# A change to a kernel

A Trainium2 kernel in Tile. Each change is traced through the code before it is run; then its result is given, and at the end why.

## The inputs

From the reference program:

~~~python
D_MODEL = 1024
BATCH = 1
SEQ = 512
DEPTH = 2
CHUNK = 64
N_META = 16
N_HEADS_A = 8
HEAD_DIM = 64
D_A = N_HEADS_A * HEAD_DIM
N_IDX_HEADS = 8
IDX_DIM = HEAD_DIM
TOPK_MAX = 256
POOL_WINDOWS = (2, 4, 8, 16)
N_POOL_GROUPS = len(POOL_WINDOWS)
D_B = D_MODEL // 2
POOL_GROUP_DIM = D_B // N_POOL_GROUPS
Q_BLOCK = 128
ROPE_THETA = 10000.0
EPS = 1e-6
NEG_INF = -1e30
IN_WIDTHS = (D_A, HEAD_DIM, HEAD_DIM, D_A, D_B, D_B, N_IDX_HEADS * IDX_DIM, IDX_DIM, N_IDX_HEADS, 2 * D_MODEL)
D_IN = sum(IN_WIDTHS)
kernel_name = 'hybrid_dsa_pool_gated_block'
_drawn_inputs = setup_inputs
def setup_inputs(seed: int = 0) -> dict:
    key = jax.random.key(seed)
    ks = jax.random.split(key, 12)
    def nrm(k, shape, scale):
        return scale * jax.random.normal(k, shape, jnp.float32)
    return {
        'x': nrm(ks[0], (BATCH, SEQ, D_MODEL), 1.0),
        'meta_tokens': nrm(ks[1], (N_META, D_MODEL), 1.0),
        'norm_gain': 1.0 + nrm(ks[2], (DEPTH, D_MODEL), 0.05),
        'w_in': nrm(ks[3], (DEPTH, D_MODEL, D_IN), D_MODEL ** -0.5),
        'q_norm_gain': 1.0 + nrm(ks[4], (DEPTH, HEAD_DIM), 0.05),
        'k_norm_gain': 1.0 + nrm(ks[5], (DEPTH, HEAD_DIM), 0.05),
        'pool_w': nrm(ks[6], (DEPTH, N_POOL_GROUPS, POOL_GROUP_DIM, POOL_GROUP_DIM), POOL_GROUP_DIM ** -0.5),
        'pool_b': nrm(ks[7], (DEPTH, D_B), 0.02),
        'pool_scale': 1.0 + nrm(ks[8], (DEPTH, D_B), 0.1),
        'w_branch_a': nrm(ks[9], (DEPTH, D_A, D_MODEL), D_A ** -0.5),
        'w_branch_b': nrm(ks[10], (DEPTH, D_B, D_MODEL), D_B ** -0.5),
        'w_out': nrm(ks[11], (DEPTH, D_MODEL, D_MODEL), D_MODEL ** -0.5),
    }
def setup_inputs(seed=0):
    import zlib
    import numpy as np
    out = dict(_drawn_inputs(seed))
    spreads = {}
    factors = {'q_norm_gain': 8.0, 'k_norm_gain': 8.0, 'pool_b': 6.016}
    for name, (base, spread) in spreads.items():
        noise = np.random.default_rng([zlib.crc32(name.encode()), seed]).standard_normal(out[name].shape)
        drawn = base * np.exp(spread * noise) if base else spread * noise
        out[name] = jnp.asarray(drawn.astype(out[name].dtype))
    for name, factor in factors.items():
        out[name] = (out[name] * factor).astype(out[name].dtype)
    return out
~~~

## The kernel

This version passes the check below. Parts that the changes do not touch are left out, as marked.

~~~python
from collections import deque
from contextlib import ExitStack, nullcontext
import concourse.bass as bass
import concourse.tile as tile
from concourse import mybir
from concourse._compat import with_exitstack
F32 = mybir.dt.float32
F32R = mybir.dt.float32r
AF = mybir.ActivationFunctionType
OP = mybir.AluOpType
AX = mybir.AxisListType
D = 1024
KT = D // 128
T = 528
NM = 16
NH = 8
HD = 64
EPS = 1e-6
BIG = 1e30
TAKEN = -3e38
IDX_SCALE = (NH ** -0.5) * (HD ** -0.5)
TOK = [(0, 16), (16, 128), (144, 128), (272, 128), (400, 128)]
HB = 272
# ... lines 24 to 30 stand in the diff
W1 = 4
LAG0 = 2
LAG2 = 3
FI = 6
QN = 2
R_IDX = 3
UF = 2
QI = 3
LEAD = 5
MIXED = 10
NK = [144, 272, 400, 528]
KPARTS = [[(0, 144)], [(0, 272)], [(0, 400)], [(0, 272), (272, 256)]]
KV = 200
class Metered:
    def __init__(self, engine, cost):
        self.engine, self.cost, self.us = engine, cost, 0.0
    def __getattr__(self, name):
        fn = getattr(self.engine, name)
        def call(*a, **k):
            self.us += self.cost(name, *a)
            return fn(*a, **k)
        return call
def cols(ap):
    n = 1
    for d in ap.shape[1:]:
        n *= d
    return n
def pe_cost(name, out, a, b):
    if name == "transpose":
        return 0.082 if a.dtype == F32R else 0.107
    n = cols(b)
    if a.dtype == F32R:
        return max(n / 2167, 0.107)
    return 4 * n / 2400 / (2 if out.shape[0] <= 64 else 1)
def dve_cost(name, out, a=None, *rest):
    if name == "memset":
        return 0.1
    n = max(cols(out), cols(a))
    return 0.15 + n * (0.00052 if name in ("tensor_copy", "tensor_scalar") else 0.00104)
@with_exitstack
def tile_block(ctx: ExitStack, tc: tile.TileContext, x, meta, w_in, pool_w, w_a, w_b, w_out, rows, hgain, c_tab, out):
    nc = tc.nc
    act, gp = nc.scalar, nc.gpsimd
    pe, dve = Metered(nc.tensor, pe_cost), Metered(nc.vector, dve_cost)
    one = ctx.enter_context(tc.tile_pool(name="one", bufs=1))
    wpool = ctx.enter_context(tc.tile_pool(name="wpool", bufs=2))
    tmp = ctx.enter_context(tc.tile_pool(name="tmp", bufs=2))
    psum = ctx.enter_context(tc.tile_pool(name="psum", bufs=4, space=bass.MemoryType.PSUM))
    ctx.enter_context(tc.manual_schedule(engines={mybir.EngineType.PE, mybir.EngineType.DVE}))
    def f(ap):
        return ap.bitcast(F32)
    BANKS = {"d": 3, "a": 4, "v": 1}
    def bank(tag, dt=F32):
        return psum.tile([128, 512], dt, tag=tag, name=tag, bufs=BANKS[tag])
    def w_rows(w, c0, cols):
# ... lines 86 to 92 stand in the diff
        chunks.append([(wi[:, :, 2176:2432], 0)])
# ... lines 94 to 100 stand in the diff
        first_mixed.add(len(chunks))
        mixed |= set(range(len(chunks), len(chunks) + MIXED))
        chunks += [[(wi[:, :, c:c + 256], 0)] for c in (640, 896, *mb, 2760, 3016, 3272, 3528)]
        chunks += [[(w_rows(w_a[l], c, 512), 0)] for c in (0, 512)]
        chunks += [[(w_rows(w_out[l], c, 256), 0)] for c in (0, 256, 512, 768)]
    W = {"load": 0, "prep": 0, "use": 0}
    raws, ready = {}, {}
    def w_place():
        c = W["load"]
        W["load"] += 1
        kt = chunks[c][0][0].shape[1]
        raws[c] = [wpool.tile([128, kt // 2, 2048 // kt], F32, tag="raw", name="raw", bufs=4) for s in range(2)]
        return c
    def w_fetch(c, s):
        kt = chunks[c][0][0].shape[1]
        if c in mixed:
            src, _ = chunks[c][0]
            for e in range(2):
                nc.sync.dma_start(quarters(c)[s][:, e], src[:, 4 * s:4 * s + 4, 128 * e:128 * e + 128])
            return
        for src, o in chunks[c]:
            nc.sync.dma_start(raws[c][s][:, :, o:o + src.shape[2]], src[:, s * kt // 2:(s + 1) * kt // 2, :])
# ... lines 123 to 129 stand in the diff
            for s in range(2):
                w_fetch(c, s)
    prep_q = deque()
    hold = [10 ** 6]
    popped = [0]
    progress = {}
    def prep_one():
        popped[0] += 1
        prep_q.popleft()()
    def w_tile():
        return wpool.tile([128, 1024], F32R, tag="w", name="w", bufs=8)
    def w_prep_enqueue(casts_first=False, after=None):
        c = W["prep"]
        if c >= len(chunks):
            return
        W["prep"] += 1
        kt = chunks[c][0][0].shape[1]
        cols = 2048 // kt
        if c in plain:
            return
        ready[c] = {}
        if c in mixed:
            prep_q.extend(mixed_prep(c))
            return
        parts = ready[c] = ([], [])
        def split(which):
            t = w_tile().rearrange("p (k e) -> p k e", e=cols)
            parts[which].extend(t[:, k] for k in range(kt // 2))
            return t
        his = {}
        def high(s):
            his[s] = split(0)
            act.copy(his[s], raws[c][s])
        def low(s):
            dve.tensor_sub(split(1), raws[c][s], f(his[s]))
            if s == 1 and c not in keep:
                del raws[c]
                w_load()
        def second():
            low(0)
            high(1)
        def minus(s):
            t = split(1)
            act.activation(t, raws[c][s], AF.Copy, scale=-1.0)
            gp.dma_start(t, raws[c][s], accum_op=OP.add)
        def plus(s):
            t = split(0)
            act.copy(t, raws[c][s])
            if s == 1:
                del raws[c]
                w_load()
        def highs():
            with tc.issue_after(after) if after else nullcontext():
                high(0)
                high(1)
        if casts_first:
            prep_q.extend((highs, lambda: low(0), lambda: low(1)))
        elif c in by_dma:
            prep_q.extend((lambda: minus(0), lambda: minus(1), lambda: plus(0)))
            if c in metas:
                prep_q.append(lambda: meta_queries(metas[c], raws[c]))
            prep_q.append(lambda: plus(1))
        else:
            prep_q.extend((lambda: high(0), second, lambda: low(1)))
    def mixed_prep(c):
        r0, r1 = quarters(c)
        blk = {"a11": r0[:, 0], "a21": r0[:, 1], "a12": r1[:, 0], "a22": r1[:, 1]}
        src = {"a11": "a11", "a12": "a12", "a22": "a22", "s3": "a11", "s2": "s2", "s1": "a21", "s4": "a12"}
        ops = ready[c]
        def hi(n):
            t = w_tile().rearrange("p (s k e) -> p s k e", s=2, k=4)
            ops[n] = t
            act.copy(t[:, 0], blk[src[n]])
        def lo(n):
            dve.tensor_sub(ops[n][:, 1], blk[src[n]], f(ops[n][:, 0]))
        def mix(eng, to, x, y, op):
            eng.tensor_tensor(blk[to], blk[x], blk[y], op=op)
        def i0():
            if c in first_mixed:
                sum_by_dma(blk["a21"], blk["a22"])
            hi("a11")
        def i1():
            lo("a11")
            hi("a12")
        def i2():
            lo("a12")
            blk["s2"] = tmp.tile([128, 544], F32, tag="L", name="s2", bufs=LB)[:, :512].rearrange(
                "p (k e) -> p k e", k=4)
            mix(dve, "s2", "a11", "a21", OP.add)
            sum_by_dma(blk["a12"], blk["s2"])
            mix(dve, "a11", "s2", "a22", OP.subtract)
        def i3():
            hi("s2")
        def i4():
            lo("s2")
            if c + 1 in mixed:
                r0, r1 = quarters(c + 1)
                sum_by_dma(r0[:, 1], r1[:, 1])
            hi("s1")
        def i5():
            lo("s1")
# ... lines 231 to 241 stand in the diff
        def counted(fn):
            def item():
                fn()
                progress[c] += 1
            return item
        progress[c] = 0
        return [counted(fn) for fn in (i0, i1, i2, i3, i4, i5, i6, i7, i8)]
    def flush_prep():
        while prep_q:
            prep_one()
    def chunk(ahead=True):
        flush_prep()
        c = W["use"]
        W["use"] += 1
        if ahead:
            w_prep_enqueue()
        return ready.pop(c)
    pend = deque()
    fill = deque()
    count = [0]
    rate = [1]
    def later(fn, n=2):
        pend.append((count[0] + n, fn))
    def pump(n=1):
        for _ in range(n):
            while fill:
                try:
                    next(fill[0])
                    break
                except StopIteration:
                    fill.popleft()
    credit = [0.0]
    sel = deque()
    spare, seen = [0.0], [0.0, 0.0]
    def half_done():
        credit[0] += rate[0] / 2
        n = int(credit[0])
        credit[0] -= n
        pump(n)
    def group_done():
        count[0] += 1
        due = [p for p in pend if p[0] <= count[0]]
        for p in due:
            pend.remove(p)
        for p in due:
            p[1]()
        if prep_q and hold[0]:
            hold[0] -= 1
            prep_one()
        half_done()
# ... lines 292 to 294 left out
        while spare[0] > 0 and sel:
            before = dve.us
            try:
                next(sel[0])
            except StopIteration:
                sel.popleft()
            spare[0] -= dve.us - before
        seen[1] = dve.us
    def flush():
        while pend:
            pend.popleft()[1]()
    def drain():
        while fill:
# ... lines 308 to 380 left out
    def tables(l, keys):
        if keys:
            gk = tmp.tile([128, 64], F32, tag="gk", name="gk", bufs=1)
            gp.tensor_scalar(gk, gains[:, 1, l], -0.125, None, op0=OP.mult)
# ... lines 385 to 389 left out
        s4 = stab.rearrange("p t (a d) -> p t a d", a=2)
        gp.tensor_tensor(Cg, ctab, bc(g), op=OP.mult)
        gp.tensor_tensor(Sg.rearrange("p t (a d) -> p t a d", a=2), s4, sw(g), op=OP.mult)
    def inv_rms(o, i, eng=gp):
        half = mhalf[:o.shape[0], :1].to_broadcast(list(o.shape))
        if i is not None:
            eng.tensor_scalar(o, i, EPS, None, op0=OP.add)
        return gp.tensor_tensor(o, o, half, op=OP.pow).ins
    hhi = one.tile([128, KT, T], F32R, name="hhi")
    hlo = one.tile([128, KT, T], F32R, name="hlo")
    H = hhi, hlo
    NF = [None]
    NM = []
# ... lines 403 to 414 left out
    def norm_half(l, hf, rstd, lag=1, pool=(1, 3, 5, 7), done=False):
        a, n = (0, HB) if hf == 0 else (HB, T - HB)
        column = (lambda k: None) if done else norm_cols(l, rstd, (0, 1, 2) if hf == 0 else (3, 4))
        nf = [NF[0][k // 4][:, k % 4, a:a + n] for k in range(KT)]
        for k in range(KT + lag):
# ... lines 420 to 422 left out
            if k >= lag:
                j = k - lag
                (gp if j in pool else dve).tensor_sub(hlo[:, j, a:a + n], nf[j], f(hhi[:, j, a:a + n]))
# ... lines 426 to 432 left out
    def meta_sum(ps, n, then):
        part = tmp.tile([128, HB], F32, tag="tt", name="part", bufs=6)
        act.copy(part[:, :n], ps[:, :n])
        def add():
# ... lines 437 to 439 left out
        later(add, 1)
    def meta_queries(g, raw):
# ... lines 442 to 444 left out
        later(lambda: meta_sum(ps, 256, lambda total: q_post(0, total, True, dst, g)), 1)
# ... lines 446 to 490 left out
    def kv_post(l, t, ps):
# ... lines 492 to 497 left out
        if l == 0:
            act.activation(ss[:m], ss[:m], AF.Relu, bias=e0[:m, t:t + 1])
            gp.tensor_tensor(rk0[:m, t:t + 1], ss[:m], mhalf[:m], op=OP.pow)
# ... lines 501 to 513 left out
        if t:
            act.activation(V[:, t - 1, :], ps[:, 64:128], AF.Copy, scale=half)
            if t == 1:
                act.activation(X0["w"], ps[:, 192:200], AF.Copy, scale=plain_)
                later(late_weights, 1)
# ... lines 519 to 521 left out
        else:
# ... lines 523 to 528 left out
            later(meta_values, 3)
        gp.tensor_tensor(t1[:m, :128], t1[:m, :128], t2[:m, :128], op=OP.add)
# ... lines 531 to 548 left out
        later(second, 1)
        later(third, 2)
        later(trans, 4)
    def q_post(t, ps, normed, dst, g=0):
# ... lines 553 to 562 left out
            sq = tmp.tile([128, HB], F32, tag="tt", name="sq", bufs=6)
            act.activation(sq[:m, :256], ps[:m, :256], AF.Square, scale=HD ** -0.5)
            ss = small(4, "ss4")
            rq = small(4, "rq")
        def norms():
            dve.tensor_reduce(ss[:m], sq[:m, :256].rearrange("p (h d) -> p h d", h=4), axis=AX.X, op=OP.add)
            inv_rms(rq[:m] if t == 0 else RQ[:, t - 1, 4 * g:4 * g + 4], ss[:m], dve)
        if normed and t == 0:
            norms()
        gp.tensor_tensor(t1[:m, :256], t1[:m, :256], t2[:m, :256], op=OP.add)
        if normed:
            qs = tmp.tile([128, 544], F32R, tag="L", name="qs", bufs=LB)[:, :512].rearrange("p (h c) -> p h c", h=4)
        else:
            qs = tmp.tile([128, 4, 128], F32R, tag="P", name="qs", bufs=PB)
        def second():
            if normed and t == 0:
                dve.tensor_tensor(v1, v1, rq[:m, :, None].to_broadcast([m, 4, 64]), op=OP.mult)
            act.copy(qs[:m, :, 0:64], v1)
            if normed and t:
                norms()
        def third():
            dve.tensor_sub(qs[:m, :, 64:128], v1, f(qs[:m, :, 0:64]))
        def trans():
            tp = bank("a", F32R)
            for h in range(4):
                pe.transpose(tp[:, h * 128:h * 128 + m], qs[:m, h, :], identr[:m, :m])
            act.copy(dst, f(tp).rearrange("p (h c) -> p h c", h=4)[:, :, :m])
        later(second, 1)
        later(third, QN if normed else QI)
        later(trans, QN + 1 if normed else QI + 1)
    SC = {}
    def index_steps(i, g, qS):
        n = NK[i]
        for hh in range(4):
            h = 4 * g + hh
            r = tmp.tile([128, 544], F32, tag="L", name="r", bufs=LB)
            for o, w in KPARTS[i]:
                ps = bank("a")
                pe.matmul(ps[:, :w], qS[:, hh, :], KI[0][:, 0, o:o + w], start=True, stop=False)
                pe.matmul(ps[:, :w], qS[:, hh, :], KI[0][:, 1, o:o + w], start=False, stop=True)
                e = min(w, n - o)
                act.activation(r[:, o:o + e], ps[:, :e], AF.Relu, scale=wab[:, i - 1, h:h + 1])
            later(lambda h=h, r=r: accumulate(i, h, r), 1)
            yield
    def accumulate(i, h, r):
        n = NK[i]
        if h == 0:
            SC[i] = tmp.tile([128, n], F32, tag=f"sc{i}", name=f"sc{i}", bufs=1)
            dve.tensor_scalar(SC[i], r[:, :n], wsg[:, i - 1, 0:1], 0.0, op0=OP.mult, op1=OP.add)
        else:
# ... lines 613 to 620 stand in the diff
        w4 = X0["w"].rearrange("p (g a b) -> p a g b", g=2, a=2)
        for a in range(2):
            pe.matmul(wp[64 * a:64 * a + 64, :4].rearrange("p (g b) -> p g b", g=2), ident[:, 64:128], w4[:, a],
                      start=True, stop=True)
        act.activation(X0["abs"], wp[:, :4], AF.Abs, scale=IDX_SCALE)
        act.activation(X0["sign"], wp[:, :4], AF.Sign, scale=-1.0)
    def late_queries(g, raw, now):
        ps = bank("d")
        for k in range(KT):
            for a in range(2):
                pe.matmul(ps[64 * a:64 * a + 64, :128], NF[0][k // 4][:, k % 4, 80:144],
                          raw[k // 4][:, k % 4, 128 * a:128 * a + 128], start=k == 0, stop=k == KT - 1,
                          skip_group_check=True)
        def post():
            p3 = ps[:, :128].rearrange("p (h d) -> p h d", h=2)
            t1 = tmp.tile([128, HB], F32, tag="tt", name="t1", bufs=6)
            t2 = tmp.tile([128, HB], F32, tag="tt", name="t2", bufs=6)
            v1 = t1[:, :128].rearrange("p (h d) -> p h d", h=2)
            dve.tensor_tensor(v1, p3, ctab0[:, None, :].to_broadcast([128, 2, 64]), op=OP.mult)
            dve.tensor_tensor(t2[:, :128].rearrange("p (h a d) -> p h a d", h=2, a=2), swapped(ps[:, :128], 2),
                              stab0.rearrange("p (a d) -> p a d", a=2)[:, None, :, :].to_broadcast([128, 2, 2, 32]),
                              op=OP.mult)
            gp.tensor_tensor(t1[:, :128], t1[:, :128], t2[:, :128], op=OP.add)
            qs = tmp.tile([128, 2, 128], F32R, tag="P", name="qs", bufs=PB)
            dst = tmp.tile([128, 2, 128], F32R, tag="B", name="q0", bufs=8)
            def trans():
                tp = bank("a", F32R)
                for b in range(2):
                    pe.transpose(tp[:, b * 128:b * 128 + 128], qs[:, b, :], identr)
                act.copy(dst, f(tp)[:, :256].rearrange("p (h c) -> p h c", h=2))
            later(lambda: act.copy(qs[:, :, 0:64], v1), 1)
            later(lambda: dve.tensor_sub(qs[:, :, 64:128], v1, f(qs[:, :, 0:64])), QI)
            later(trans, QI + 1)
            later(lambda: fill.append(late_scores(g, dst)), FI - 1)
        if now:
            post()
        else:
            later(post, 1)
    def late_scores(g, q):
        n = NK[0]
        for b in range(2):
            r = tmp.tile([128, 544], F32, tag="L", name="r", bufs=LB)
            ps = bank("a")
            pe.matmul(ps[:, :n], q[:, b, :], KI[0][:, 0, :n], start=True, stop=False)
            pe.matmul(ps[:, :n], q[:, b, :], KI[0][:, 1, :n], start=False, stop=True)
            e = 2 * g + b
            act.activation(r[:, n - 1::-1], ps[:, :n], AF.Relu, scale=X0["abs"][:, e:e + 1])
            later(lambda e=e, r=r: late_sum(e, r), 1)
            yield
    def late_sum(e, r):
        n = NK[0]
        if e == 0:
            SC[0] = tmp.tile([128, n], F32, tag="sc0", name="sc0", bufs=1)
            dve.tensor_scalar(SC[0], r[:, :n], X0["sign"][:, 0:1], 0.0, op0=OP.mult, op1=OP.add)
        else:
            dve.scalar_tensor_tensor(SC[0], r[:, :n], X0["sign"][:, e:e + 1], SC[0], op0=OP.mult, op1=OP.add)
        if e == 3:
            later(late_fold, 1)
# ... lines 679 to 686 left out
    def topk_steps(tiles):
        for rnd in range(16):
            now = [i for i in tiles if i or rnd < 2]
            m8 = {}
            for i in now:
                m8[i] = small(8, "m8")
                dve.max(m8[i], SC[i])
            yield
            for i in now:
                dve.match_replace(SC[i], m8[i], SC[i], TAKEN)
            yield
        for i in tiles:
            dve.tensor_scalar(SC[i], SC[i], TAKEN, BIG, op0=OP.not_equal if i else OP.is_equal, op1=OP.mult)
            if i == 0:
                dve.memset(SC[0][0:64, 0:64], BIG)
        yield
# ... lines 703 to 705 left out
    def attention(ensure):
        st, pvs, pms, turned = {}, {}, {}, []
        def logits(u):
# ... lines 709 to 714 left out
            for hh in range(2):
                h = 2 * j + hh
                qS = QS[i, h // 4][:, h % 4, :]
                for pi, (o, w) in enumerate(KPARTS[i]):
# ... lines 719 to 721 left out
                    st[u].append((hh, pi, o, w, ps))
        def soft(u):
# ... lines 724 to 726 left out
            L = {}
            for hh, pi, o, w, ps in st[u]:
# ... lines 729 to 731 left out
                dve.tensor_tensor_reduce(L[hh][:, o:o + e], ps[:, :e], SC[i][:, n - 1::-1] if i == 0 else SC[i][:, o:o + e], 1.0,
                                         3e38 if pi == 0 else mn[:, hh:hh + 1], op0=OP.add, op1=OP.min,
# ... lines 734 to 740 left out
        def scale(u):
# ... lines 742 to 746 left out
            for hh in range(2):
                act.activation(L[hh][:, 16:n], L[hh][:, 16:n], AF.Copy, scale=rs[:, hh:hh + 1])
                (gp if j < 3 else dve).tensor_scalar(pms[i][:, 2 * j + hh, :], L[hh][:, 0:16], rs[:, hh:hh + 1], None, op0=OP.mult)
            st[u] = L
        def turn(u):
            i = u // 4
            L = st[u]
            pts = []
            for b0 in range(1, i + 2, 2):
# ... lines 756 to 763 left out
                pts.append((bs, pt))
# ... lines 765 to 784 left out
        def gated(i):
# ... lines 786 to 788 left out
            split_q.append((s, 128))
        for u in range(-1, 17):
# ... lines 791 to 797 left out
            if u >= 1:
                turned.append(u - 1)
                if u % 4 == 0 or (u > 8 and u % 2 == 0):
                    while turned:
# ... lines 802 to 805 left out
            if u >= 1 and u % 4 == 0:
                while SIL["made"] < 8:
# ... lines 808 to 814 left out
    def meta_attn(qm):
# ... lines 816 to 840 left out
        split_q.append((0, 16))
        yield
    def sums_of_h(l, s0, n2):
        ts_ = one.tile([128, 2, 2, 4, T // 2], F32R, tag="R", name="hsum")
        c0, c1 = slice(s0, s0 + n2), slice(s0 + n2, s0 + 2 * n2)
        far = dram.tile([128, 2, 2, 2, n2], F32, name=f"far{l}")
        nf = NF[0]
        t1_ = []
        def sums(g):
            k = slice(2 * g, 2 * g + 2)
            a0, a1, b0, b1 = nf[0][:, k, c0], nf[0][:, k, c1], nf[1][:, k, c0], nf[1][:, k, c1]
            dve.tensor_tensor(a0, a0, a1, op=OP.subtract)
            dve.tensor_tensor(a1, b1, a1, op=OP.subtract)
            dve.tensor_tensor(b1, b1, a0, op=OP.add)
            dma(far[:, 0, g], a0)
            act.copy(ts_[:, 1, 0, k, :n2], a1)
            act.activation(ts_[:, 0, 0, k, :n2], b1, AF.Copy, scale=-1.0)
        def lows(g):
            k = slice(2 * g, 2 * g + 2)
            a1, b0, b1 = nf[0][:, k, c1], nf[1][:, k, c0], nf[1][:, k, c1]
            dve.tensor_tensor(b0, b1, b0, op=OP.subtract)
            dma(far[:, 1, g], b0)
            dve.tensor_sub(ts_[:, 1, 1, k, :n2], a1, f(ts_[:, 1, 0, k, :n2]))
            dve.scalar_tensor_tensor(ts_[:, 0, 1, k, :n2], b1, -1.0, f(ts_[:, 0, 0, k, :n2]), op0=OP.mult,
                                     op1=OP.subtract)
        back = {}
        def fetch(w, g):
            k = slice(2 * g, 2 * g + 2)
            t = SIL["a"][:, k, :n2] if w == 0 else sheet(T, "hsheet")[:, :2 * n2].rearrange("p (k c) -> p k c", k=2)
            back[w, g] = [(k, t)]
            for k, t in back[w, g]:
                dma(t, far[:, w, g, k.start - 2 * g:k.stop - 2 * g])
        def high(w, g):
            if w == 0 and not t1_:
                t1_.append(one.tile([128, 2, 4, T // 2], F32R, tag="Alo", name="hsum1"))
            for k, t in back[w, g]:
                act.copy(H[0][:, k, c1] if w else t1_[0][:, 0, k, :n2], t)
        def low(w, g):
            for k, t in back.pop((w, g)):
                hi, lo = [H[s][:, k, c1] if w else t1_[0][:, s, k, :n2] for s in range(2)]
                dve.tensor_sub(lo, t, f(hi))
        early = deque([lambda: sums(0), lambda: lows(0), lambda: sums(1), lambda: lows(1)])
        late = deque([lambda: fetch(1, 0), lambda: fetch(1, 1), lambda: high(1, 0), lambda: low(1, 0),
                      lambda: high(1, 1), lambda: low(1, 1), lambda: fetch(0, 0), lambda: fetch(0, 1)])
        def last_sum():
            for g in range(2):
                high(0, g)
            for g in range(2):
                low(0, g)
        operands = {
            "a11": lambda s, k: H[s][:, k, c0],
            "a12": lambda s, k: H[s][:, 4 + k, c0],
            "s4": lambda s, k: H[s][:, 4 + k, c1],
            "s1": lambda s, k: t1_[0][:, s, k, :n2],
            "s2": lambda s, k: ts_[:, 0, s, k, :n2],
            "s3": lambda s, k: ts_[:, 1, s, k, :n2],
            "a22": lambda s, k: H[s][:, k, c1],
# ... lines 898 to 905 stand in the diff
            c = W["use"]
            W["use"] += 1
            ops = ready[c]
            w_prep_enqueue()
            bs = [bank("d") for _ in range(3)]
            U, S, X = (bs[r] for r in ROLES[q % 3])
            done = [0]
            def product(ps, name, start):
                while progress[c] <= NEEDS[name]:
                    prep_one()
                B, wt = operands[name], ops[name]
                for k in range(4):
                    for e, (x, y) in enumerate(((0, 0), (0, 1), (1, 0))):
                        pe.matmul(ps[:, :n2], wt[:, x, k], B(y, k), start=start and k == e == 0,
# ... lines 920 to 925 stand in the diff
                    prep_one()
            def gate(eh, t, src, in_sheet):
                j = 2 * g + eh
                cs = slice(s0 + t * n2, s0 + (t + 1) * n2)
                sign = -1.0 if eh else 1.0
                if g < 0:
                    d = sa[:, 2 * q + eh, cs]
                    act.activation(d, src, AF.Tanh, scale=0.5)
                    def product_():
                        dve.scalar_tensor_tensor(d, d, sign, src, op0=OP.add, op1=OP.mult)
                        SIL["made"] += 1
                    later(product_, 2)
                elif g < 4:
                    th = src if in_sheet else sheet(n2, "th")[:, :n2]
                    act.activation(th, src, AF.Tanh, scale=0.5 * sign)
                    d = zb[:, j, cs]
                    later(lambda: dve.scalar_tensor_tensor(d, th, 1.0, d, op0=OP.add, op1=OP.mult), 2)
                else:
                    act.activation(ta[j - KT][:, cs], src, AF.Tanh, scale=0.5 * sign)
            def total(eh, t, ps, part):
                o = sheet(n2, "c")[:, :n2]
                dve.tensor_tensor(o, ps[:, :n2], part, op=OP.add)
                gate(eh, t, o, True)
            def out(ps, name):
                o = sheet(n2, name)[:, :n2]
                act.copy(o, ps[:, :n2])
                return o
            if g >= 4:
                for j in (2 * g - KT, 2 * g + 1 - KT):
                    ta[j] = tmp.tile([128, T], F32, tag="B", name="ta", bufs=8)
            product(U, "a11", True)
            p1 = out(U, "p1")
            end()
            product(X, "a12", True)
            end()
            product(U, "s2", False)
            u = out(U, "u2")
            total(0, 0, X, p1)
            end()
            product(S, "s1", True)
            p5 = out(S, "p5")
            end()
            if q == MIXED - 1:
                alos()
            product(U, "s3", False)
            total(1, 1, U, p5)
            end()
            product(S, "s4", False)
            end()
            product(U, "a22", False)
            total(0, 1, S, u)
            gate(1, 0, U[:, :n2], False)
            end()
            splits()
# ... lines 980 to 995 left out
    def x_roots(tiles):
# ... lines 997 to 1002 left out
        with tc.issue_after(inv_rms(rstd[:, c], ss0[:, c])):
            gp.tensor_scalar(e0[:, c], ss0[:, c], EPS, EPS * EPS, op0=OP.mult, op1=OP.add)
# ... lines 1005 to 1016 left out
    def first_keys():
# ... lines 1018 to 1036 left out
        dve.tensor_reduce(fold, ident.rearrange("p (j c) -> p c j", j=4), axis=AX.X, op=OP.add)
# ... lines 1038 to 1050 left out
        for b in range(2):
            NM.append(tmp.tile([128, 4, 32], F32, tag="pm", name="nm"))
# ... lines 1053 to 1056 left out
    def x_group(t):
        ps = bank("d")
        x_mm(ps, t, range(KT))
        later(lambda: kv_post(0, t, ps), 2)
# ... lines 1061 to 1063 left out
    for l in range(2):
# ... lines 1065 to 1068 left out
        def turn_rows(k):
# ... lines 1070 to 1076 left out
            later(leave, 1)
        rate[0] = R_IDX
        def index_queries(t, g, w):
            qi = tmp.tile([128, 4, 128], F32R, tag="B", name="qi", bufs=8)
            ps = tok_group(t, w)
            later(lambda: q_post(t, ps, False, qi), 1)
            later(lambda: fill.append(index_steps(t - 1, g, qi)), FI)
# ... lines 1084 to 1091 left out
        for t in (1, 2):
            later(lambda t=t, ps=pss[t]: kv_post(l, t, ps), 1)
        later(lambda ps=pss[0]: meta_sum(ps, KV, lambda total: kv_post(l, 0, total)), 1)
# ... lines 1095 to 1099 left out
        if l == 0:
# ... lines 1101 to 1119 left out
            order = ("q", 3), ("q", 4)
        else:
# ... lines 1122 to 1124 left out
            order = ("q", 2), ("k", 3), ("k", 4), ("q", 3), ("q", 4)
        for what, t in order:
            if what == "k":
                ps = plain_group(t, raws[kv])
                later(lambda t=t, ps=ps: kv_post(l, t, ps), 1)
# ... lines 1130 to 1145 left out
                dma(kept[:, k, :], RES[0][:, k, :])
            group_done()
        s0, n2 = (0, T // 2) if l == 0 else (16, (T - 16) // 2)
        early, late, last_sum, operands = sums_of_h(l, s0, n2)
        def queries(g):
            w = chunk()
            for t in range(1, 5):
                dst = QS[t - 1, g] = tmp.tile([128, 4, 128], F32R, tag="B", name="qq", bufs=8)
                ps = tok_group(t, w)
                later(lambda t=t, ps=ps, dst=dst: q_post(t, ps, True, dst, g), 1)
                group_done()
        tables(l, False)
        sb = one.tile([128, 4, T], F32, tag="D", name="silb")
        for c in range(2):
            w = chunk()
            for mi in range(2):
                j = 2 * c + mi
                for hf, a, n, o in halves:
                    ps = dense(w, mi, a, n)
                    th = sheet(n, "th")
                    act.activation(th[:, :n], ps[:, :n], AF.Tanh, scale=0.5)
                    later(lambda th=th, ps=ps, j=j, a=a, n=n: dve.scalar_tensor_tensor(
                        sb[:, j, a:a + n], th[:, :n], 1.0, ps[:, :n], op0=OP.add, op1=OP.mult), 1)
                    group_done()
                    if hf and early:
                        early.popleft()()
        pw = tmp.tile([128, 4, 128], F32, tag="B", name="pw", bufs=8)
        nc.sync.dma_start(pw, pool_w[l].rearrange("g c d -> c g d"))
        mhi = one.tile([128, 4, T], F32R, tag="Ahi", name="mhi")
        mlo = one.tile([128, 4, T], F32R, tag="Alo", name="mlo")
        def finish(j, u, cur):
            dve.scalar_tensor_tensor(cur[:, 16:544], cur[:, 16:544], 1.0 / (2 << j), u[:, 16:544], op0=OP.mult,
                                     op1=OP.subtract)
        def mix(j, u, pj, l=l, pw=pw, sb=sb, mhi=mhi, mlo=mlo, halves=halves):
            b = parT[:, 16 + 4 * l + j:17 + 4 * l + j]
            s = psc[:, 4 * l + j:4 * l + j + 1]
            pss = []
            for hf, a, n, o in halves:
                ps = bank("a")
                pe.matmul(ps[:, :n], pw[:, j, :], pj[:, 16 + a:16 + a + n], start=True, stop=True)
                pss.append(ps)
            def second():
                for (hf, a, n, o), ps in zip(halves, pss):
                    d = sb[:, j, a:a + n]
                    dve.scalar_tensor_tensor(d, ps[:, :n], b, d, op0=OP.add, op1=OP.mult)
                    act.activation(mhi[:, j, a:a + n], d, AF.Copy, scale=s)
            def third():
                for hf, a, n, o in halves:
                    dve.scalar_tensor_tensor(mlo[:, j, a:a + n], sb[:, j, a:a + n], s, f(mhi[:, j, a:a + n]),
                                             op0=OP.mult, op1=OP.subtract)
# ... lines 1196 to 1201 stand in the diff
                j = 2 * c + mi
                u = tmp.tile([128, 544], F32, tag="L", name="u", bufs=LB)
                gp.memset(u[:, 0:16], 0.0)
                for hf, a, n, o in full:
                    ps = dense(w, mi, a, n)
                    act.copy(u[:, 16 + a:16 + a + n], ps[:, :n])
                    group_done()
                cur, other = u, None
                for e in range(j + 1):
                    d = 1 << e
                    lo_ = 2 * d - 1
                    nxt = other if other is not None else tmp.tile([128, 544], F32, tag="L", name="us", bufs=LB)
                    gp.tensor_tensor(nxt[:, lo_:544], cur[:, lo_:544], cur[:, lo_ - d:544 - d], op=OP.add)
                    other = cur if cur is not u else None
                    cur = nxt
                gp.tensor_tensor(cur[:, 16:32], cur[:, 16:32], rect[:, j, :], op=OP.mult)
                later(lambda j=j, u=u, cur=cur: finish(j, u, cur), UF + j // 2)
# ... lines 1219 to 1231 stand in the diff
                        sel.popleft()
            yield from attention(ensure)
            if l == 0:
                yield from meta_attn(qm)
        for _ in range(2):
            late.popleft()()
        late.appendleft(lambda: None)
        for c in range(2):
            w = chunk()
            if c == 1:
# ... lines 1242 to 1250 stand in the diff
                    if late and (l == 1 or hf):
                        late.popleft()()
                    group_done() if hf else half_done()
        hold[0] = 10 ** 6
        last_sum()
        ahi = one.tile([128, 4, T], F32R, tag="Ahi", name="ahi")
        alo = one.tile([128, 4, T], F32R, tag="Alo", name="alo")
        alo_q = []
        def splits():
            while split_q:
                a, n = split_q.pop(0)
                act.copy(ahi[:, :, a:a + n], sa[:, :, a:a + n])
                alo_q.append((a, n))
        def alos(keep=0):
# ... lines 1265 to 1271 stand in the diff
        flush()
        for c in range(2):
            w = chunk()
            for mi in range(4):
                j = 4 * c + mi
                for hf, a, n, o in (halves if l == 0 else [(0, 16, HB - 16, 0), (1, HB, T - HB, 0)]):
                    ps = dense(w, mi, a, n, (ahi, alo), 4, True)
                    d = ta[j][:, a:a + n]
                    dve.scalar_tensor_tensor(d, d, 1.0, ps[:, :n], op0=OP.add, op1=OP.mult)
                    dve.tensor_add(d, d, zb[:, j, a:a + n])
                    act.copy(hhi[:, j, a:a + n], d)
                    if j < KT - 1:
                        pool_end = gp.tensor_sub(hlo[:, j, a:a + n], d, f(hhi[:, j, a:a + n]))
                    else:
                        dve.tensor_sub(hlo[:, j, a:a + n], d, f(hhi[:, j, a:a + n]))
                    if hf:
                        group_done()
                if c == 0:
                    if mi == 0:
                        RES[0] = one.tile([128, KT, T] if l == 0 else [128, 4, D], F32, tag="R", name="res")
                    if l == 0:
                        for k in (2 * mi, 2 * mi + 1):
                            dma(RES[0][:, k, :], kept[:, k, :])
                    else:
                        dma(RES[0][:, mi, :], kept[128 * mi:128 * mi + 128, :])
        if l == 0:
            with tc.issue_after(pool_end.ins):
                tables(1, True)
            sq = tmp.tile([128, 544], F32, tag="L", name="sqs", bufs=LB)
            mm = one.tile([128, 5], F32, name="msq")
            dve.memset(mm, 1.0)
            def out_group(w, mi, j, halves):
                for hf, a, n, o in halves:
                    ps = dense(w, mi, a, n, late="k" if j == hf == 0 else False)
                    d = RES[0][:, j, a:a + n]
                    dve.scalar_tensor_tensor(d, ps[:, :n], 0.5, d, op0=OP.mult, op1=OP.add)
                    if j == 0:
                        act.activation(sq[:, a:a + n], d, AF.Square, scale=D ** -0.5)
                    elif j < KT - 1:
                        t = tmp.tile([128, HB], F32, tag="tt", name="tq", bufs=6)
                        act.activation(t[:, :n], d, AF.Square, scale=D ** -0.5)
                        gp.tensor_tensor(sq[:, a:a + n], sq[:, a:a + n], t[:, :n], op=OP.add)
                    else:
                        t = last[hf] = tmp.tile([128, HB], F32, tag="tt", name="tl", bufs=6)
                        act.activation(t[:, :n], d, AF.Square, scale=D ** -0.5)
                    group_done()
            last = {}
            def stats(hf):
                sp = bank("a")
                for t in ((0, 1, 2) if hf == 0 else (3, 4)):
# ... lines 1322 to 1326 left out
                for m, cc in ((16, slice(0, 1)), (128, slice(1, 3))) if hf == 0 else ((128, c),):
                    dve.tensor_scalar(mm[:m, cc], sp[:m, cc], EPS, None, op0=OP.add)
                inv_rms(mm[:, c], None)
            room[0] = one.tile([128, 4, 512], F32, tag="D", name="turned")
            for c in range(2):
                w = chunk()
                for mi in range(2):
                    out_group(w, mi, 2 * c + mi, halves)
                    later(lambda k=2 * c + mi: turn_rows(k), 2)
# ... lines 1336 to 1338 left out
            for hs in (halves[:1], halves[1:]):
# ... lines 1340 to 1344 left out
                if hs[0][0] == 0:
                    later(lambda: stats(0), 1)
                    later(lambda: norm_half(1, 0, mm, LAG2), 2)
            hooks = {0: lambda: stats(1), 1: lambda: norm_half(1, 1, mm, KT)}
        else:
            for c in range(4):
                w = chunk()
                for t in range(1, 5):
# ... lines 1353 to 1362 left out
                    dve.scalar_tensor_tensor(ot[:, :256], ps[:, :256], 0.5, rt, op0=OP.mult, op1=OP.add)
# ... lines 1364 to 1366 left out
_OUT = (1, 512, 1024)
# ... lines 1368 to 1390 left out
def kernel(**inputs):
# ... lines 1392 to 1400 left out
    for name, a in given:
        arrays[f"in_{name}_dram"] = a
        args.append(nc.dram_tensor(f"in_{name}_dram", a.shape, mybir.dt.from_np(a.dtype), kind="ExternalInput").ap())
    args.append(nc.dram_tensor("out_0_dram", _OUT, F32, kind="ExternalOutput").ap())
# ... lines 1405 to 1408 left out
~~~

## The check

Each version is built for the chip and then run in the instruction-level simulator with its race detector on. The run must end, and the outputs must be finite and agree with the reference within bounds. A version can fail by a data race, a semaphore race, a deadlock, NaN or inf, wrong values, a read of memory that it has not written, or a refusal by the build. The simulator fills memory that was never written with NaN and refuses most reads of bytes that still belong to an earlier tile. Tile gives a tile its slot at its first write; tiles of one tag take their slots in the order in which the code first writes them, while other ready work may be reordered; a deadlock over slots is found when the kernel is built.

## Change 1, to the kernel above

~~~diff
--- before.py
+++ after.py
@@ -24,7 +24,8 @@
 NCOL = 968
 LB = 6
 PB = 4
-R_ATT = (1.88, 1.65)
+R_ATT = (2.04, 1.82)
+ATT = 4
 FULL = 1.0
 CAP = 1.5
 W0 = 16
@@ -86,7 +87,7 @@
         return w.rearrange("(k p) e -> p k e", p=128)[:, :, c0:c0 + cols]
     chunks = []
     mixed, first_mixed, by_dma, plain, keep = set(), set(), set(), set(), set()
-    metas = {7: 0, 8: 1}
+    metas = {5: 0, 8: 1}
     for l in range(2):
         wi = w_rows(w_in[l], 0, w_in.shape[2])
         keep |= {len(chunks), len(chunks) + 2}
@@ -94,7 +95,7 @@
         plain.add(len(chunks))
         chunks.append([(wi[:, :, 512:640], 0), (wi[:, :, 2688:2816], 128)])
         mb = [3784, 4040, 4296, 4552]
-        order = [2432, 1664, 1920, 1408, 1152, 0, 256]
+        order = [2432, 1664, 1920, 0, 1408, 1152, 256]
         chunks += [[(wi[:, :, c:c + 256], 0)] for c in order]
         chunks += [[(w_rows(w_b[l], c, 512), 0)] for c in (0, 512)]
         by_dma |= set(range(len(chunks) - 8, len(chunks)))
@@ -123,7 +124,7 @@
     def quarters(c):
         return [t.rearrange("p k c -> p (k c)").rearrange("p (e k c) -> p e k c", e=2, k=4) for t in raws[c]]
     def sum_by_dma(to, x):
-        gp.dma_start(to, x, accum_op=OP.add)
+        tc.keep_in_program_order(gp.dma_start(to, x, accum_op=OP.add))
     def w_load():
         if W["load"] < len(chunks):
             c = w_place()
@@ -231,11 +232,11 @@
             hi("s3")
         def i6():
             lo("s3")
+        def i7():
             hi("s4")
-        def i7():
-            lo("s4")
             hi("a22")
         def i8():
+            lo("s4")
             lo("a22")
             del raws[c]
             w_load()
@@ -613,8 +614,8 @@
             dve.scalar_tensor_tensor(SC[i], r[:, :n], wsg[:, i - 1, h:h + 1], SC[i], op0=OP.mult, op1=OP.add)
         if h == NH - 1:
             dve.memset(SC[i][0:64, n - 64:n], -BIG)
-            if i % 2:
-                sel.append(topk_steps([i - 1, i]))
+            if i:
+                sel.append(topk_steps([0, 1] if i == 1 else [i]))
     X0 = {name: one.tile([128, n], F32, name=f"late_{name}") for name, n in (("w", NH), ("abs", 4), ("sign", 4))}
     def late_weights():
         wp = bank("a")
@@ -898,8 +899,8 @@
         }
         return early, late, last_sum, operands
     ROLES = [(0, 1, 2), (2, 0, 1), (1, 2, 0)]
-    NEEDS = {"a11": 1, "a12": 2, "s2": 4, "s1": 5, "s3": 6, "s4": 7, "a22": 8}
-    def mix_gates(sa, zb, ta, s0, n2, operands, splits, alos):
+    NEEDS = {"a11": 1, "a12": 2, "s2": 4, "s1": 5, "s3": 6, "s4": 8, "a22": 8}
+    def mix_gates(sa, zb, ta, s0, n2, operands, splits, alos, begin):
         base = popped[0] - progress[W["use"]]
         for q in range(MIXED):
             g = q - 2
@@ -920,6 +921,8 @@
                                   stop=k == 3 and e == 2, skip_group_check=True)
             def end():
                 done[0] += 1
+                if q == 0 and done[0] == ATT:
+                    begin()
                 group_done()
                 while prep_q and (popped[0] < base + 9 * q + LEAD + done[0] * 9 // 7 or
                                   (q == MIXED - 1 and done[0] > 4)):
@@ -1196,6 +1199,7 @@
             later(second, 1)
             later(third, 2)
         drain()
+        queries(0)
         for c in (1, 0):
             w = chunk()
             for mi in (1, 0):
@@ -1219,13 +1223,12 @@
                 later(lambda j=j, u=u, cur=cur: mix(j, u, cur), UF + 1 + j // 2)
         zb = one.tile([128, KT, T], F32, tag="C", name="zb")
         ta = {}
-        queries(0)
         queries(1)
         sa = one.tile([128, 4, T], F32, tag="D", name="sila")
         SIL["a"], SIL["made"] = sa, 0
         def attend():
             def ensure(i):
-                while len(sel) > (1 if i < 2 else 0):
+                while len(sel) > min(3 - i, 2):
                     try:
                         next(sel[0])
                     except StopIteration:
@@ -1242,9 +1245,6 @@
                 hold[0] = 5
             for mi in range(4):
                 j = 4 * c + mi
-                if j == 6:
-                    fill.append(attend())
-                    rate[0] = R_ATT[l]
                 for hf, a, n, o in halves:
                     ps = dense(w, mi, a, n, (mhi, mlo), 4)
                     act.copy(zb[:, j, a:a + n], ps[:, :n])
@@ -1265,7 +1265,10 @@
             while len(alo_q) > keep:
                 a, n = alo_q.pop(0)
                 dve.tensor_sub(alo[:, :, a:a + n], sa[:, :, a:a + n], f(ahi[:, :, a:a + n]))
-        mix_gates(sa, zb, ta, s0, n2, operands, splits, alos)
+        def begin(l=l, attend=attend):
+            fill.append(attend())
+            rate[0] = R_ATT[l]
+        mix_gates(sa, zb, ta, s0, n2, operands, splits, alos, begin)
         drain()
         splits()
         alos()
~~~

### Trace

1. The diff, in order.
   - `R_ATT` becomes (2.04, 1.82) and `ATT = 4` is new: the attention pump rate and start point.
   - `metas` becomes {5: 0, 8: 1}.
   - `order` moves column 0 from sixth to fourth place. Tags touched: "raw", "w".
   - `sum_by_dma` wraps its DMA in `tc.keep_in_program_order`.
   - `hi("s4")` moves from i6 to i7, and `lo("s4")` from i7 to i8.
   - `sel` receives [0, 1], [2], [3] instead of [0, 1], [2, 3].
   - `NEEDS["s4"]` goes from 7 to 8, and `mix_gates` takes `begin`.
   - `end()` calls `begin` at q = 0, done = 4.
   - `queries(0)` moves ahead of the pool loop. Its tags include "B", "L", "tt"; banks "d", "a".
   - `ensure` gets a new bound.
   - The start of attention at `j == 6` goes, and a `begin` closure is added.

2. Chunk numbers. Does each use still get its own columns? Per layer, index 0 is 2176, index 1 is the plain chunk, and the order list fills 2 to 8. New: 2→2432, 3→1664, 4→1920, 5→0, 6→1408, 7→1152, 8→256. Uses after index 2 run: silb two chunks (3, 4), `queries(0)` (5), pool c = 1 then 0 (6, 7), `queries(1)` (8). 1408 serves pool c = 1 and 1152 serves c = 0, as before. `metas` names 5 for group 0 and 8 for group 1, the chunks of columns 0 and 256. `by_dma` is range(3, 11) in layer 0, so both stay in the branch that tests `metas`. All agree.

3. Meta queries for group 0 now run while chunk 4 is in use. Are the rope tables ready? `tables(l, False)` stands before the silb loop. Chunk 5 takes four "w" tiles of 8, and the `chunk()` that takes chunk 4 enqueues it, so chunk 5 is split during chunk 4, after the tables. Could the early sums have changed its operand? In layer 0 `sums` overwrites all of `nf[0][:, k, c0]`. The old run at chunk 7 came after those sums too, so its operand was one that survives them; `NM` holds separate 32-column tiles. The body of `meta_queries` is partly left out.

4. Overlap of meta work with queries. Chunk 5's items pop one per group: minus, minus, plus, meta at the last silb group; `meta_sum` and `q_post` then fall inside `queries(0)`. Formerly chunk 7's items popped over the four groups of pool c = 0 and fell inside `queries(0)` alike. Chunk 8 now pops during pool c = 0, followed by `queries(1)`, the old pattern. Load on "tt" (6 bufs) is of a kind already carried.

5. Tag "L" (6) where `queries(0)` meets the pool. Call the count after t = 4 n. `later(..., 1)` falls due in the same `group_done`, so its `q_post` runs at n; `second` first writes qs at n+1, `third` is at n+2, `trans` at n+3. Slot order: qs2, qs3, u3 (memset), qs4, us3a, us3b: six. qs2 is transposed at n+1, so u2 gets its slot; qs3 is free at n+2 and qs4 at n+3, giving us2a and us2b (written after j = 2's groups, n+4). u1 waits for j = 3's `finish` and `mix`, at n+5 and n+6. PE reaches that `mix` after j = 1's two dense groups, which take two of three "d" banks. No circle forms.

6. Tag "B" (8). pw is written first, then four qq from `queries(0)`, then four from `queries(1)`: nine. The ninth needs pw free. pw's last reader is `mix` for j = 0, due UF + 1 = 3 groups after its second group. The last qq's first write is `trans`, issued three groups after t = 4. The ninth write is after the last mix in PE order, so it closes.

7. Mixed prep. Items i0 to i8 give progress 1 to 9. `lo("s4")` now sits in i8, and the test `progress[c] <= NEEDS[name]` with 8 pops until progress is 9. s3 stays at 6 with `lo("s3")` in i6. Does `blk["a12"]` change between i7 and i8? The DMA sum into it is in i2. `del raws[c]` follows both lows in i8. The pace at done = 4 is 5 + 5 = 10 items, past the nine needed. "w" tiles are still first written in the order a11, a12, s2, s1, s3, s4, a22; a22 reuses the slot of the previous chunk's s4, whose product is long issued.

8. Top-k. Accumulations finish in the order i = 1, 2, 3 by the FIFO `fill`, so `sel` is [0, 1], [2], [3]. `ensure`: i = 0 and 1 leave at most 2 entries (first done), i = 2 leaves 1, i = 3 leaves 0. Each tile's selection is done before its use. In `topk_steps([2])` every round includes tile 2, and `max` → `match_replace` is a dependency through m8 for which Tile places the wait. The Trainium skill says the DRAIN alone does not make a same-engine read-after-write safe, so that generated wait is what matters, and pool tiles have it. The final `is_equal` branch touches only i = 0, in the first entry.

9. Later start of attention. ta tiles share tag "B" with QS: q = 6 needs 2 slots, q = 7 four, q = 8 six, q = 9 eight. An ACT write waiting for a slot would hold a "d" bank and could stop PE before the freeing logits. Is attention far enough on? `half_done` adds rate / 2. Layer 0: at the start of q = 6 the new count is 39 groups × 1.02 ≈ 39.8 against the old 43.2; at q = 9, 61.2 against 63; the totals are 68.3 and 69.6. Taking roughly equal steps for u = -1 to 16, q = 6 meets u ≈ 9 (blocks 0 and 1 freed, 4 slots for 2). q = 8 meets u ≈ 12 (6 for 6), and q = 9 u ≈ 14 with logits looking one ahead. Layer 1: 54.6 against 55.3 at q = 9, nearly equal. The exact yields are left out, but by these counts the lag in layer 0 falls from 3.4 steps at the start of q = 6 to 1.8 at q = 9. The later start also meets `SIL["made"] < 8` with no idle turns: `made` reaches 8 around q = 2, when attention is near u = 2.

10. Tags "Alo" and "Ahi". hsum1 is last read by product "s1" at q = 9, and the `alos()` in that q follows it; the remainder runs after `drain()`. `begin` binds `attend` and `l` by default arguments, and `drain()` ends the generator in the same layer. `rate[0]` returns to `R_IDX` in the next layer.

11. `tc.keep_in_program_order` appears nowhere else in the printed code. Its effect on the build cannot be read here. Keeping these accumulating DMAs in order adds no backward dependency visible in i0, i2 or i4.

12. Weighing. No printed line gives a fault. The riskiest new accesses are the ta writes into QS slots, closed by the rates that make up for the later start, and `lo("s4")`, closed by `NEEDS["s4"] = 8`. What remains is a slot deadlock from attention lag, or the unseen method. The forecast is a pass.

Verdict before the run: it passes the check (chance of passing: 75 in 100).

### Result

The version read memory that it had not written, or went out of bounds.

~~~text
RuntimeError: Attempt to read data for sbuf tensor mlo_1370 (id: 186) accessed memory that's potentially conflicting with
  - nf_200 (line 411, id: 44)
~~~

## Trying a fix

The message says that a read of `mlo_1370` met bytes still belonging to `nf_200`, the tile made at line 411: that part of `mlo` was not yet written. Let N be the count after the last pool group, j = 0. Its `mix` is due at `UF + 1` = 3, hence N+3, `second` at N+4 and `third`, which writes `mlo[:, 0]`, at N+5. With `queries(0)` moved ahead of the pool loop, only the four groups of `queries(1)` follow, ending at N+4. The first `dense` on `(mhi, mlo)` then precedes `third`; formerly eight groups stood there. The repair must issue `third` for j = 0 by N+4. Shortening its delay does this without flushing the query callbacks; for j = 1 it already falls at N+3.

~~~diff
--- before.py
+++ after.py
@@ -1198,5 +1198,5 @@
                                              op0=OP.mult, op1=OP.subtract)
             later(second, 1)
-            later(third, 2)
+            later(third, 2 if j else 1)
         drain()
         queries(0)
~~~

For j = 0, `second` and `third` now fall due together at N+4, and the list keeps `second` first, so `mhi` and then `mlo` are written before the first `dense`. VectorE must wait there for the ScalarE write of `mhi`, which needs no later VectorE work. No tile or slot is added. The first fault may have hidden a wrong value or a race in the moved meta queries or the later attention, whose bodies are partly left out. Chance of passing: 77 in 100.

The patched version passed the check.

The run confirms that issuing `third` for j = 0 with `second` removes the refused read; the patched version was not run on a chip. The patch cures the fault, since the write of `mlo` now precedes its first read in the code. It gives up the one group between `second` and `third` for j = 0, and no slack is left. That j = 1 falls at N+3 takes `full`, in left-out lines, to hold two entries.

## Why change 1 failed

The rule comes from the check: most reads of bytes still belonging to an earlier tile are refused, as this one was, so the write of the bytes that such a read takes has to stand ahead of that read in the code. Nothing but the number of groups in between gave that order. `chunk()` flushes only `prep_q`, not `pend`, so a pending `third` waits for its count. A chip would multiply stale bytes of the earlier tile and give wrong values (not run), because the read is issued before the write.

The trace in hindsight. Step 6 held the number and stopped short: "pw's last reader is `mix` for j = 0, due UF + 1 = 3 groups after its second group." It followed `mix` only as a reader of pw, and did not go on to `later(third, 2)`, which `mix` queues for two groups later, or to the reader of mlo. Step 5 likewise treated the moved `queries(0)` only as a load on tags and banks. No step asked what the four removed groups had been separating.

Step 12's "No printed line gives a fault" is therefore false: the delays and the four `group_done()` calls of `queries(1)` are printed.

The due counts in step 5 and the group and pump counts in step 9 hold on recount, but they concern slots and attention rate, not this read. Step 5 is wrong that u1 waits for j = 3's `finish` and `mix`: one of the two `us` tiles of j = 3 is last read by its final `gp.tensor_tensor` add, so a slot comes free before both. That slip hid no fault.

To carry over. When a block whose groups advance a `later` counter is moved away, add up the whole chain of nested delays to each write and compare it with the groups left before the first read of those bytes.
